# A change to a kernel

A Trainium2 kernel in Tile. Each change is traced through the code before it is run; then its result is given, and at the end why.

## The inputs

From the reference program:

~~~python
D_MODEL = 1024
BATCH = 1
SEQ = 1024
DEPTH = 1
CHUNK = 64
D_MIX = D_MODEL
D_A = D_MIX // 2
D_B = D_MIX - D_A
A_HEADS = 4
A_HEAD_DIM = D_A // A_HEADS
SGU_BLOCK = 128
B_HEADS = 4
B_V_DIM = D_B // B_HEADS
B_QK_DIM = B_V_DIM // 2
D_QK = B_HEADS * B_QK_DIM
QK_CONV = 4
D_FF = 2816
FFN_CONV = 3
LN_EPS = 1e-5
DEEPNORM_ALPHA = (2 * DEPTH) ** 0.25
DEEPNORM_BETA = (8 * DEPTH) ** -0.25
D_IN = 2 * D_A + 2 * D_QK + 2 * D_B + 2 * B_HEADS
SPLITS = [D_A, 2 * D_A, 2 * D_A + 2 * D_QK, 2 * D_A + 2 * D_QK + D_B,
          2 * D_A + 2 * D_QK + 2 * D_B, 2 * D_A + 2 * D_QK + 2 * D_B + B_HEADS]
kernel_name = 'hybrid_sgu_mlstm_deepnorm_encoder'
_first_inputs = setup_inputs
_narrow_inputs = setup_inputs
~~~

The reference program's inputs, by name, type and shape:

~~~text
x: float32 [1, 1024, 1024]
w_in: float32 [1, 1024, 2568]
b_igate: float32 [1, 4]
b_fgate: float32 [1, 4]
qk_conv_w: float32 [1, 4, 512]
qk_conv_b: float32 [1, 512]
sgu_w: float32 [1, 4, 128, 128]
sgu_b: float32 [1, 4, 128]
sgu_ln_g: float32 [1, 4, 128]
sgu_ln_b: float32 [1, 4, 128]
mh_norm_g: float32 [1, 4, 128]
w_out: float32 [1, 1024, 1024]
ln1_g: float32 [1, 1024]
ln1_b: float32 [1, 1024]
ffn_w_up: float32 [1, 1024, 5632]
ffn_conv_w: float32 [1, 3, 2816]
ffn_conv_b: float32 [1, 2816]
ffn_w_down: float32 [1, 2816, 1024]
ln2_g: float32 [1, 1024]
ln2_b: float32 [1, 1024]
~~~

## The kernel

This version passes the check below. Parts that the changes do not touch are left out, as marked.

~~~python
from contextlib import ExitStack
import concourse.bass as bass
import concourse.tile as tile
from concourse import mybir
from concourse._compat import with_exitstack
from concourse.masks import make_identity
F32 = mybir.dt.float32
F32R = mybir.dt.float32r
AF = mybir.ActivationFunctionType
ALU = mybir.AluOpType
PSUM = bass.MemoryType.PSUM
DRAM = bass.MemoryType.DRAM
P = 128
D = 1024
T = 1024
NT = T // P
NK = D // P
NF = 22
NC = NF // 2
H = 4
DK = 64
DV = 128
EPS = 1e-5
ALPHA = 2.0 ** 0.25
KSCALE = DK ** -0.5
NSW = 5
NWARM = 6
NRAW = 4
SLOT = 1040
@with_exitstack
def hybrid_encoder_layer(ctx, tc, xT, x, w_qk, w_vg, w_au, w_av, w_o, w_out, w_up, w_down,
# ... lines 32 to 34 left out
    pool = ctx.enter_context(tc.tile_pool(name="static", bufs=1))
    tmp = ctx.enter_context(tc.tile_pool(name="tmp", bufs=2))
    psum = ctx.enter_context(tc.tile_pool(name="psum", bufs=4, space=PSUM))
    dpool = ctx.enter_context(tc.tile_pool(name="dram", bufs=1, space=DRAM))
    XH = [pool.tile([P, NK, 512], F32R, name=f"XH{i}") for i in range(2)]
    XL = [pool.tile([P, NK, 512], F32R, name=f"XL{i}") for i in range(2)]
    WH = [pool.tile([P, SLOT], F32R, name=f"WH{i}") for i in range(NSW)]
    WL = [pool.tile([P, SLOT], F32R, name=f"WL{i}") for i in range(NSW)]
    RW = pool.tile([P, NRAW * SLOT // 2], F32, name="RW")
    RAW = [RW[:, i * (SLOT // 2):(i + 1) * (SLOT // 2)] for i in range(NRAW)]
    AP_ = [pool.tile([P, 2064], F32, name=f"AP{i}") for i in range(2)]
    ACC = [AP_[i // 2][:, (i % 2) * 1032:(i % 2) * 1032 + 1032] for i in range(4)]
    ACC += [pool.tile([P, 1032 if i < 6 else 1024], F32, name=f"ACC{i}") for i in range(4, 8)]
    QK, U = ACC[0:4], ACC[4:8]
    JJ = pool.tile([P, 2048], F32R, name="JJ")
    J = [JJ[:, i * 1024:(i + 1) * 1024] for i in range(2)]
    V = [pool.tile([P, 1032], F32, name=f"V{i}") for i in range(4)]
    late = {3: V[0], 9: V[2], 10: V[3]}
    fcw = pool.tile([P, 3 * NF], F32, name="fcw")
    fcb = pool.tile([P, NF], F32, name="fcb")
    gates = pool.tile([P, 2, NT, H], F32, name="gates")
    ectx, eright = ExitStack(), ExitStack()
    early = ectx.enter_context(tc.tile_pool(name="early", bufs=1))
    earlyr = eright.enter_context(tc.tile_pool(name="earlyr", bufs=1, side="right"))
    TXE = [early.tile([P, NK, 512], F32R, name=f"TXE{i}") for i in range(2)]
    T3E = earlyr.tile([P, 4, 512], F32R, name="T3E")
    mctx, rctx, fpool_r = ExitStack(), ExitStack(), ExitStack()
    def mmps(name="mm"):
        return psum.tile([P, 512], F32, name="mm")
    def smps():
        return psum.tile([P, 512], F32, name="sm")
    def split_hi(hi, src):
        nc.scalar.copy(hi, src)
    def split_lo(lo, src, hi):
        nc.vector.tensor_tensor(lo, src, hi.bitcast(F32), op=ALU.subtract)
    chunks = []
    def add(ap, n):
        chunks.append((ap, n))
        return len(chunks) - 1
# ... lines 74 to 80 left out
    NMIX = len(chunks)
# ... lines 82 to 95 left out
            return
        nc.sync.dma_start(raw, chunks[n][0][:, lo:hi])
        if n < 4 or n >= c_out[0]:
            split_hi(h, raw)
            split_lo(l, raw, h)
            return
        with tc.high_priority():
            split_hi(h, raw)
            split_lo(l, raw, h)
    def load(n):
        if n < NMIX and callable(chunks[n][0]):
            chunks[n][0](n)
        elif n < NMIX:
            cols = chunks[n][1]
            load_part(n, 0, cols // 2)
            load_part(n, cols // 2, cols)
        else:
            prep(2 * n)
    ASEQ = [(p, j) for p in range(2) for j in ("S2", "S3", "A22", "S1", "S4")]
    asrc = {}
    def au_raw(p):
        return (V[2], V[3]) if p else (RW[:, 0:1024], RW[:, 1024:2048])
    def load_au_raw(p):
        for j in range(2):
            nc.sync.dma_start(au_raw(p)[j][:, 0:1024], w_au[2 * p + j])
    def load_as(i):
        for q in range(2):
            p, name = ASEQ[2 * i + q]
            if name == "S2":
                a11, a12, a21, a22 = (t[:, j * 512:(j + 1) * 512] for t in au_raw(p) for j in range(2))
                if p == 0:
                    load_au_raw(0)
                s3 = U[3][:, p * 512:(p + 1) * 512]
                nc.vector.tensor_tensor(s3, a11, a21, op=ALU.subtract)
                nc.vector.tensor_tensor(a21, a21, a22, op=ALU.add)
                nc.vector.tensor_tensor(a11, a21, a11, op=ALU.subtract)
                nc.vector.tensor_tensor(a12, a12, a11, op=ALU.subtract)
                asrc.update(S2=a11, S3=s3, A22=a22, S1=a21, S4=a12)
            split(2 * (c_as[0] + i) + q, asrc[name])
    VPRODS = ("P2", "P1", "P5", "P6", "P3", "P7", "P4")
    nvr = 0
    def load_vg(j):
        name = VPRODS[j]
        def raw_vg(f, k, i, dst=None):
            nonlocal nvr
            if dst is None:
                dst = RAW[nvr % 2]
                nvr += 1
            nc.sync.dma_start(dst, w_vg[f, k, :, i * 520:(i + 1) * 520])
            return dst
        for i in range(2):
            ch = RAW[2 + i]
            if name == "P2":
                src = raw_vg(0, 1, i)
            elif name == "P1":
                src = raw_vg(0, 0, i)
            elif name == "P5":
                src = raw_vg(1, 0, i, ch)
                nc.vector.tensor_tensor(ch, ch, raw_vg(1, 1, i), op=ALU.add)
            elif name == "P6":
                src = ch
                nc.vector.tensor_tensor(ch, ch, raw_vg(0, 0, i), op=ALU.subtract)
            elif name == "P3":
                src = raw_vg(0, 1, i)
                nc.vector.tensor_tensor(src, src, ch, op=ALU.subtract)
            elif name == "P7":
                src, other = raw_vg(0, 0, i), raw_vg(1, 0, i)
                nc.vector.tensor_tensor(src, src, other, op=ALU.subtract)
            else:
                src = raw_vg(1, 1, i)
            n = c_vg[j] % NSW
            wh, wl = (w[n][:, i * 520:(i + 1) * 520] for w in (WH, WL))
            split_hi(wh, src)
            split_lo(wl, src, wh)
    def elem(e, n=1):
        s_, o = (e // 2) % NSW, (e % 2) * 512
        return WH[s_][:, o:o + n * 512], WL[s_][:, o:o + n * 512]
    EARLY = 3
    SEQ = [(p, j) for p in range(EARLY) for j in (0, 1)] + [(p, j) for p in range(EARLY) for j in range(2, 7)]
    SEQ += [(p, j) for p in range(EARLY, NF) for j in range(7)]
    POS = {pj: E0 + i for i, pj in enumerate(SEQ)}
    GU = RW[:, 0:2048]
    def raw_of(p, j, n=1):
        if j in (0, 1):
            return (late[3] if p == 1 else RW)[:, j * 512:(j + n) * 512]
        if j == 6:
            return RW[:, 1536:2048]
        return AP_[0][:, (j - 2) * 512:(j - 2 + n) * 512]
    def load_up(p, parts=(0, 1)):
        for i in parts:
            nc.sync.dma_start(GU[:, i * 1024:(i + 1) * 1024], w_up[p, i])
    def sums(p):
        a11, a12, s2, s1, s3, s4, a22 = (raw_of(p, j) for j in range(7))
        a21 = RW[:, 1024:1536]
        nc.vector.tensor_tensor(s1, a21, a22, op=ALU.add)
        nc.vector.tensor_tensor(s2, s1, a11, op=ALU.subtract)
        nc.vector.tensor_tensor(s3, a11, a21, op=ALU.subtract)
        nc.vector.tensor_tensor(s4, a12, s2, op=ALU.subtract)
    def runs(s, left=False):
        if s >= 7 * NC:
            return []
        if s == 7 * NC - 1:
            return [(s, 1)] if left else []
        return [(s, 2)] if s // NC == (s + 1) // NC else [(s, 1), (s + 1, 1)]
    PRODS = ("P2", "P1", "P5", "P6", "P3", "P7", "P4")
    TSRC = {"P1": (0, 0), "P5": (0, 1), "P6": (1, 1), "P3": (1, 1), "P7": (0, 0), "P2": (1, 0), "P4": (1, 0)}
    wdn = w_down.rearrange("(c q p) d -> q p c d", q=2, p=P)
    TR = [late[9][:, 0:1024], late[10][:, 0:1024], RW[:, 0:1024], RW[:, 1024:2048]]
    ntr = 0
    def load_t(dst, name, c, n):
        q, hf = TSRC[name]
        nc.sync.dma_start(dst, wdn[q][:, c:c + n, hf * 512:hf * 512 + 512])
    def prep_t(s, n):
        nonlocal ntr
        name, c = PRODS[s // NC], s % NC
        ch = chain[0][:, c * 512:(c + n) * 512] if chain else None
        if name == "P1":
            raw = ch
        else:
            raw = TR[ntr % 4][:, 0:n * 512]
            ntr += 1
        load_t(raw.rearrange("p (c d) -> p c d", c=n), name, c, n)
        if name in ("P5", "P6", "P7", "P4"):
            if name in ("P5", "P6"):
                nc.vector.tensor_tensor(ch, raw, ch, op=ALU.subtract)
                raw = ch
            elif name == "P7":
                nc.vector.tensor_tensor(raw, ch, raw, op=ALU.subtract)
            else:
                nc.vector.tensor_tensor(raw, raw, ch, op=ALU.subtract)
        wh, wl = t_op(s, n)
        split_hi(wh, raw)
        split_lo(wl, raw, wh)
    def t_op(s, n=1):
        return (JJ[:, 0:512], JJ[:, 512:1024]) if s == 7 * NC - 1 else elem(E1 + s, n)
    chain = []
    def split(e, src, n=1):
        wh, wl = elem(e, n)
        split_hi(wh, src)
        split_lo(wl, src, wh)
    def prep(e):
        if e >= E1:
            for s, n in runs(e - E1):
                prep_t(s, n)
            return
        i = e - E0
        two = SEQ[i:i + 2]
        if i == 0:
            load_up(0)
        if two[0][0] == two[1][0] and two[0][1] in (0, 2, 3, 4):
            p, j = two[0]
            if j == 2 and p > 0:
                sums(p)
            split(e, raw_of(p, j, 2), 2)
            return
        for q, (p, j) in enumerate(two):
            if j == 2 and p > 0:
                sums(p)
            split(e + q, raw_of(p, j))
            if j == 6 and p + 1 < NF:
                load_up(p + 1)
    def done_elem(e):
        if e % 2 == 1:
            prep(e - 1 + 2 * NSW)
    def done(n):
        if n + NSW < NMIX + 3:
            load(n + NSW)
    def wv(n, a):
        return (WH[n % NSW][:, 0:chunks[n][1]].rearrange("p (a b) -> p a b", a=a),
                WL[n % NSW][:, 0:chunks[n][1]].rearrange("p (a b) -> p a b", a=a))
    nc.vector.memset(ACC[3][:, 0:P], 0.0)
    warm = smps()
    for _ in range(NWARM):
        nc.tensor.matmul(warm[:, 0:P], ACC[3][:, 0:P], ACC[3][:, 0:P], start=True, stop=True)
    def load_x(k, hf, stage):
        raw = stage[k // 2][:, (k % 2) * 512:(k % 2) * 512 + 512]
        nc.sync.dma_start(raw, xT[k * P:(k + 1) * P, hf * 512:(hf + 1) * 512])
        if k == 0 and hf == 0:
            nc.vector.tensor_copy(XH[hf][:, k, :], raw)
        else:
            split_hi(XH[hf][:, k, :], raw)
        split_lo(XL[hf][:, k, :], raw, XH[hf][:, k, :])
    for k in range(NK):
        o = (k % 2) * 512
# ... lines 280 to 286 left out
    ident = pool.tile([P, P], F32, name="ident")
    make_identity(nc, ident)
    negh = pool.tile([P, H], F32, name="negh")
    nc.gpsimd.memset(negh, -0.5)
    qkcw = pool.tile([P, 16], F32, name="qkcw")
    nc.sync.dma_start(qkcw, qk_cw)
    qkcb = pool.tile([P, 4], F32, name="qkcb")
    nc.sync.dma_start(qkcb, qk_cb)
    gbias = pool.tile([P, 2, H], F32, name="gbias")
    nc.sync.dma_start(gbias[:, 0, :], b_i.partition_broadcast(P))
    nc.sync.dma_start(gbias[:, 1, :], b_f.partition_broadcast(P))
    sgb = pool.tile([P, 2, H], F32, name="sgb")
    nc.sync.dma_start(sgb[:, 0, :], sgu_g)
    nc.sync.dma_start(sgb[:, 1, :], sgu_be)
    def rstd_of(var, n):
        ve = tmp.tile([P, n], F32, name=f"ve{n}")
        nc.vector.tensor_scalar(ve, var, EPS, None, op0=ALU.add)
        rs = tmp.tile([P, n], F32, name=f"rs{n}")
        nc.gpsimd.tensor_tensor(rs, ve, negh[:, 0:n], op=ALU.pow)
        return rs
    for f in range(4):
        nc.gpsimd.memset(QK[f][:, 0:3], 0.0)
    def mm3(ps, lh, ll, rh, rl, first, last, more=False):
        nc.tensor.matmul(ps, lh, rh, start=first, stop=False, skip_group_check=more)
        nc.tensor.matmul(ps, lh, rl, start=False, stop=False, skip_group_check=more)
        nc.tensor.matmul(ps, ll, rh, start=False, stop=last, skip_group_check=more)
    XOPE = {"B11": (XH[0][:, 0:4, :], XL[0][:, 0:4, :]), "B21": (XH[0][:, 4:8, :], XL[0][:, 4:8, :]),
# ... lines 314 to 316 left out
    def split_to(xop, k, src):
        s3 = src[:, 0:1024].rearrange("p (k t) -> p k t", k=2)
        split_hi(xop[0][:, k:k + 2, :], s3)
        split_lo(xop[1][:, k:k + 2, :], s3, xop[0][:, k:k + 2, :])
    def x_sums(i):
        b11, b21, b12, b22 = U[i][:, 0:1024], U[2 + i][:, 0:1024], V[i][:, 0:1024], V[2 + i][:, 0:1024]
        nc.vector.tensor_tensor(b22, b22, b12, op=ALU.subtract)
        split_to(XOPE["T3"], 2 * i, b22)
        nc.vector.tensor_tensor(b12, b12, b11, op=ALU.subtract)
        nc.vector.tensor_tensor(b11, b22, b11, op=ALU.add)
        split_to(XOPE["T2"], 2 * i, b11)
        nc.vector.tensor_tensor(b21, b21, b11, op=ALU.subtract)
        split_to(XOPE["T4"], 2 * i, b21)
    ps4 = [mmps() for _ in range(4)]
    for k in range(NK):
        wh, wl = wv(c_qk[k // 2], 2)
# ... lines 333 to 337 left out
    for f in range(4):
        fs = slice(f * P, (f + 1) * P)
        ps = mmps()
        for k in range(NK):
            wh, wl = wv(c_qk[k // 2], 2)
# ... lines 343 to 346 left out
        for o in (0, 512):
            ct = tmp.tile([P, 512], F32, name="t2", bufs=4)
# ... lines 349 to 359 left out
    uv = [s_[:, 0:1024].rearrange("p (c h i) -> p c h i", c=2, h=H) for s_ in U]
    def u_out(f, hf, src):
        for i in range(2):
            nc.scalar.activation(uv[2 * hf + i][:, :, f, :], src[:, i * 256:(i + 1) * 256].rearrange("p (c t) -> p c t", c=2), AF.Gelu)
    def a_product(ps, e, name, first):
        wh, wl = (w.rearrange("p (k f) -> p k f", k=4) for w in elem(e))
        xh, xl = XOPE[name]
        for k in range(4):
            mm3(ps, wh[:, k, :], wl[:, k, :], xh[:, k, :], xl[:, k, :], first and k == 0, k == 3, not first)
        if e % 2 == 1:
            done(e // 2)
    def half():
        return tmp.tile([P, 512], F32, name="t2", bufs=4)
    ab = []
    for p in range(2):
        A, B, c11 = mmps(), smps(), half()
        ab.append(A)
        a_product(A, 2 * c_au[p], "B11", True)
# ... lines 378 to 381 left out
    for p in range(2):
        A, B, c12, z = ab[p], smps(), half(), half()
        e = 2 * c_as[0] + 5 * p
        a_product(A, e, "T2", False)
# ... lines 386 to 397 left out
    for i in (0, 1, 2, 3):
        nc.gpsimd.memset(vaug[i][:, :, :, DV:DV + 1], 1.0)
    def xs(t):
        ts_ = slice((t % 4) * P, (t % 4 + 1) * P)
        return XH[t // 4][:, :, ts_], XL[t // 4][:, :, ts_]
    def token_major(cset, t, width, ngrp, pss, last=NT - 1, between=None):
        xh, xl = xs(t)
        for k in range(NK):
            if k == 2 and between:
                between()
            wh, wl = wv(cset[k // 2], 2)
            for lhs, rhs, i in ((xh, wh, 0), (xh, wl, 1), (xl, wh, 2)):
                for g in range(ngrp):
                    nc.tensor.matmul(pss[g][:, 0:width], lhs[:, k, :], rhs[:, k % 2, g * width:(g + 1) * width],
                                     start=(k == 0 and i == 0), stop=(k == NK - 1 and i == 2))
            if t == last and k % 2 == 1:
                done(cset[k // 2])
    def v_product(name, bank, first):
        n = c_vg[VPRODS.index(name)]
        wh, wl = (w[n % NSW][:, 0:1040].rearrange("p (k f) -> p k f", k=4) for w in (WH, WL))
        xh, xl = XOPE[VOP[name]]
        for t in range(4):
            ts_ = slice(t * P, (t + 1) * P)
            for k in range(4):
                mm3(bank[t][:, 0:260], xh[:, k, ts_], xl[:, k, ts_], wh[:, k, :], wl[:, k, :], first and k == 0, k == 3, not first)
        done(n)
    VOP = {"P1": "B11", "P2": "B21", "P3": "B22", "P4": "T4", "P5": "T1", "P6": "T2", "P7": "T3"}
    def v_take(bank, th, g, fresh):
        for i in range(4):
            t = 4 * th + i
            v = vaug[t // 2][:, t % 2, 2 * g:2 * g + 2, 0:DV]
            new = bank[i][:, 0:256].rearrange("p (h d) -> p h d", h=2)
            if fresh:
                nc.scalar.copy(v, new)
            else:
                nc.vector.tensor_tensor(v, v, new, op=ALU.add)
            nc.vector.tensor_tensor(gates[:, g, t, :], bank[i][:, 256:260], gbias[:, g, :] if fresh else gates[:, g, t, :], op=ALU.add)
    A, B = [mmps() for _ in range(4)], [smps() for _ in range(4)]
    v_product("P2", B, True)
# ... lines 437 to 439 left out
    B = [smps() for _ in range(4)]
# ... lines 441 to 457 left out
    mix = mctx.enter_context(tc.tile_pool(name="mix", bufs=1, reuse_waits="tile"))
    mtmp = rctx.enter_context(tc.tile_pool(name="mtmp", bufs=2, side="right", reuse_waits="tile"))
    Y = [mix.tile([P, 1024], F32, name=f"Y{i}") for i in range(2)]
    M = [mix.tile([P, 1024], F32, name=f"M{i}") for i in range(2)]
    SC = mix.tile([P, 1024], F32, name="SC")
    mhg = mix.tile([P, 512], F32, name="mhg")
    nc.sync.dma_start(mhg, mh_g.partition_broadcast(P))
    swT = SC[:, 0:512].rearrange("p (h i) -> p h i", h=H)
    nc.sync.dma_start(SC[:, 0:512], sgu_wT)
    nc.gpsimd.memset(swT[64:128, :, 0:64], 0.0)
    sbb = SC[:, 512:1024]
    nc.sync.dma_start(sbb, sgu_b.partition_broadcast(P))
    ones = mix.tile([P, P], F32, name="ones")
    nc.gpsimd.memset(ones, 1.0)
    R = NT * H
    g0 = M[1]
    def gt(i):
        return g0[0:R, i * P:(i + 1) * P]
    ge = mix.tile([R, 4], F32, name="ge")
    rows = mix.tile([P, 2 * R], F32, name="rows")
    mrow = mix.tile([P, R + H], F32, name="mrow")
    dec = mix.tile([P, R], F32, name="dec")
    decp = mix.tile([P, NT, 2], F32, name="decp")
    dg = mix.tile([R, 2, R], F32, name="dg")
    mcol = mix.tile([R, 2], F32, name="mcol")
    scr = dpool.tile([2, NT, H, P], F32, name="scr")
    x1d = dpool.tile([NT, P, D], F32, name="x1d")
    sd = dpool.tile([7, NC, P, 512], F32, name="sd")
    ctok = mix.tile([P, 3, NT, H], F32, name="ctok")
# ... lines 487 to 489 left out
    wib = [mix.tile([P, 4, 2, P], F32, name=f"wib{i}") for i in range(2)]
    def gates_0():
        tp = smps()
        for g in range(2):
            nc.tensor.transpose(tp[0:R, g * P:(g + 1) * P], gates[:, g, :, :].rearrange("p c h -> p (c h)"), ident)
# ... lines 495 to 510 left out
    def gates_1():
        hp = smps()
        nc.tensor.matmul(hp[:, 0:R], bend.broadcast_to([R, P]), ident[0:R, 0:R], start=True, stop=True)
        nc.tensor.matmul(hp[:, R:2 * R], ge[:, 0:1].broadcast_to([R, P]), ident[0:R, 0:R], start=True, stop=True)
        nc.vector.tensor_copy(rows, hp[:, 0:2 * R])
        nc.vector.memset(mrow[:, 0:H], 0.0)
        ar = rows[:, 0:R].rearrange("p (c h) -> p c h", h=H)
        gr = rows[:, R:2 * R].rearrange("p (c h) -> p c h", h=H)
        mo = mrow[:, H:H + R].rearrange("p (c h) -> p c h", h=H)
        for h in range(H):
            nc.vector.tensor_tensor_scan(mo[:, :, h], ar[:, :, h], gr[:, :, h], 0.0, op0=ALU.add, op1=ALU.max)
        nc.vector.tensor_tensor(dec, rows[:, 0:R], mrow[:, 0:R], op=ALU.add)
        nc.vector.tensor_tensor(dec, dec, mrow[:, H:H + R], op=ALU.subtract)
# ... lines 524 to 538 left out
    def gates_2():
        tp2 = smps()
        for i, s_ in enumerate((uu, bm, kv)):
            nc.tensor.transpose(tp2[:, i * R:(i + 1) * R], s_, ident[0:R, 0:R])
        nc.vector.tensor_copy(ctok.rearrange("p a c h -> p (a c h)"), tp2[:, 0:3 * R])
        for i in range(2):
            for q in range(2):
                for f in range(2):
                    nc.sync.dma_start(wib[i][q * 64:(q + 1) * 64, :, f, :], scr[1, 4 * i:4 * i + 4, 2 * f + q, :].partition_broadcast(64))
    Cst = None
    yv = [s_[:, 0:1024].rearrange("p (c h d) -> p c h d", c=2, h=H) for s_ in (Y[0], Y[1], V[0], V[1])]
    def load_m(p):
        mt = M[p % 2][:, 0:1024]
        nc.sync.dma_start(mt, scr[0, 2 * p:2 * p + 2].rearrange("c h t -> (c h t)").partition_broadcast(P))
        m3 = mt.rearrange("p (a t) -> p a t", t=P)
        nc.gpsimd.affine_select(out=m3, in_=m3, pattern=[[0, 2 * H], [1, P]], compare_op=ALU.is_ge, fill=1.0e30,
                                base=0, channel_multiplier=-1)
    def exp_m(p):
        m3 = M[p % 2][:, 0:1024].rearrange("p (a t) -> p a t", t=P)
        for a in range(2 * H):
            nc.scalar.activation(m3[:, a, :], m3[:, a, :], AF.Exp, bias=ctok[:, 0, 2 * p + a // H, a % H:a % H + 1], scale=-1.0)
    stS, Cs = {}, {}
    def va_of(c):
        return vaug[c // 2][:, c % 2]
    def scores(c):
        cs = slice(c * P, (c + 1) * P)
        wt = M[(c // 2) % 2][:, 0:1024].rearrange("p (c f q t) -> p c f q t", c=2, f=2, q=2)[:, c % 2]
        st = []
        pss = [smps(), smps()]
        for f in range(2):
            for q in range(2):
                nc.tensor.matmul(pss[q][:, f * P:(f + 1) * P], QK[2 + f][q * 64:(q + 1) * 64, cs],
                                 QK[f][q * 64:(q + 1) * 64, cs], start=True, stop=True)
        for q in range(2):
            ps = pss[q]
            s_ = mtmp.tile([P, 2, P], F32, name=f"st{q}")
# ... lines 575 to 578 left out
        if c < NT - 1:
            ps = smps()
            for f in range(2):
                nc.tensor.transpose(ps[:, f * P:(f + 1) * P], QK[2 + f][:, cs], ident)
            kw = mtmp.tile([P, H, DK], F32, name="kw")
# ... lines 584 to 586 left out
        if c > 0:
            qw = mtmp.tile([P, 2, P], F32, name="qw")
            for f in range(2):
                nc.gpsimd.tensor_tensor(qw[:, f, :], QK[f][:, cs], wib[c // 4][:, c % 4, f, :], op=ALU.mult)
        if c % 2 == 1 and c // 2 + 2 < NT // 2:
            load_m(c // 2 + 2)
        stS[c] = (st, kw, qw)
    def outputs(c):
        st, kw, qw = stS.pop(c)
        va = va_of(c)
        if c < NT - 1:
            pu = smps()
            for f in range(2):
                for q in range(2):
                    nc.tensor.matmul(pu[q * 64:(q + 1) * 64, f * 129:(f + 1) * 129], kw[:, 2 * f + q, :], va[:, 2 * f + q, :],
                                     start=True, stop=True)
            Cn = Cs[c + 1] = mtmp.tile([P, 2, DV + 1], F32, name="Cst")
            for f in range(2):
                if c == 0:
                    nc.vector.tensor_copy(Cn[:, f, :], pu[:, f * 129:(f + 1) * 129])
                else:
                    nc.vector.scalar_tensor_tensor(Cn[:, f, :], Cs[c][:, f, :], decp[:, c, f:f + 1], pu[:, f * 129:(f + 1) * 129],
                                                   op0=ALU.mult, op1=ALU.add)
        den = tmp.tile([P, 2, 2], F32, name="den")
        bst = tmp.tile([P, H, 6], F32, name="bst")
        mv = tmp.tile([P, H, 2], F32, name="mv")
        nums = [mmps(), mmps()]
        for f in range(2):
            fo = slice(f * 129, (f + 1) * 129)
# ... lines 616 to 631 left out
        rr = tmp.tile([P, H], F32, name="rr")
        nc.vector.tensor_tensor(rr, den4, ctok[:, 1, c, :], op=ALU.max)
        nc.vector.reciprocal(rr, rr)
        ff = tmp.tile([P, H], F32, name="ff")
# ... lines 636 to 640 left out
    def finish(c):
        mv, rr, rs = fin.pop(c)
        ff = tmp.tile([P, H], F32, name="ff")
        nc.vector.tensor_tensor(ff, rs, rr, op=ALU.mult)
        nb = tmp.tile([P, H], F32, name="nb")
        nc.vector.scalar_tensor_tensor(nb, mv[:, :, 0], -1.0, ff, op0=ALU.mult, op1=ALU.mult)
        for h in range(H):
            y = yv[c // 2][:, c % 2, h, :]
            nc.scalar.activation(y, y, AF.Identity, bias=nb[:, h:h + 1], scale=ff[:, h:h + 1])
    unit = 0
    FIRST = 5
# ... lines 652 to 674 left out
    def gated(c):
        vg = vgs.pop(c)
        pg = smps()
        for h in range(H):
            nc.tensor.matmul(pg[:, h * P:(h + 1) * P], vg[:, h, :], swT[:, h, :], start=True, stop=True)
        sv = vg.rearrange("p h d -> p (h d)")
        for h in range(H):
            hs = slice(h * P, (h + 1) * P)
            nc.vector.scalar_tensor_tensor(sv[:, hs], pg[:, hs], sgb[:, 0, h:h + 1], sbb[:, hs], op0=ALU.mult, op1=ALU.add)
        uc = uv[c // 2][:, c % 2].rearrange("p h i -> p (h i)")
        nc.vector.tensor_tensor(uc, uc, sv, op=ALU.mult)
    vgs, vst = {}, {}
    def vnorm(c):
        vg, (mv, rs) = vgs[c], vst.pop(c)
        for h in range(H):
            nc.vector.tensor_scalar(vg[:, h, :], vg[:, h, :], mv[:, h, 0:1], rs[:, h:h + 1], op0=ALU.subtract, op1=ALU.mult)
    def gate_bias():
        pr = smps()
        nc.tensor.matmul(pr, ones, swT.rearrange("p h i -> p (h i)"), start=True, stop=True)
        for h in range(H):
            hs = slice(h * P, (h + 1) * P)
            nc.vector.scalar_tensor_tensor(sbb[:, hs], pr[:, hs], sgb[:, 1, h:h + 1], sbb[:, hs], op0=ALU.mult, op1=ALU.add)
    for c in range(NT):
        ps = mmps()
        token_major(c_av, c, 512, 1, [ps], between=mlstm_step if c == 0 else None)
        if c == 0:
            gate_bias()
# ... lines 702 to 706 left out
        vg = vgs[c] = tmp.tile([P, H, P], F32, name="t2", bufs=4)
        nc.scalar.activation(vg.rearrange("p h d -> p (h d)"), ps, AF.Gelu)
        bst = tmp.tile([P, H, 6], F32, name="bst2")
        mv = tmp.tile([P, H, 2], F32, name="mv2")
# ... lines 711 to 714 left out
    WX = [[w[0].rearrange("p k t -> p (k t)")[:, j * 1024:(j + 1) * 1024] for j in range(4)] for w in (XH, XL)]
    def load_wx(j):
        nonlocal nraw
        for hf in range(2):
            cs = slice(hf * 512, hf * 512 + 512)
            raw = RAW[nraw % NRAW][:, 0:512]
            nraw += 1
            nc.sync.dma_start(raw, w_out[(4 + j) * P:(5 + j) * P, cs])
            split_hi(WX[0][j][:, cs], raw)
            split_lo(WX[1][j][:, cs], raw, WX[0][j][:, cs])
    for t in range(NT):
        ps = mmps()
        if t >= 4:
            load_wx(t - 4)
# ... lines 729 to 734 left out
        og = tmp.tile([P, 512], F32, name="t2", bufs=4)
        nc.scalar.activation(og, ps, AF.Sigmoid)
        yc = yv[t // 2][:, t % 2].rearrange("p h d -> p (h d)")
        nc.vector.tensor_tensor(yc, yc, og, op=ALU.mult)
        nc.gpsimd.tensor_tensor(yc, yc, mhg, op=ALU.mult)
    rctx.close()
    jp = fpool_r.enter_context(tc.tile_pool(name="jp", bufs=1, side="right", reuse_waits="tile"))
    T3L = jp.tile([P, 4, 512], F32R, name="T3L")
    J += [T3L.rearrange("p k t -> p (k t)")[:, i * 1024:(i + 1) * 1024] for i in range(2)]
    acc = [a[:, 0:1024] for a in ACC]
    def yj(i):
        return J[i % 4][:, 0:512], J[i % 4][:, 512:1024]
    def prep_y(t):
        ya, yb = yj(2 * t), yj(2 * t + 1)
        src = uv[t // 2][:, t % 2].rearrange("p h i -> p (h i)")
        split_hi(ya[0], src)
        split_lo(ya[1], src, ya[0])
        pt = smps()
        for h in range(H):
            nc.tensor.transpose(pt[:, h * P:(h + 1) * P], yv[t // 2][:, t % 2, h, :], ident)
        split_hi(yb[0], pt)
        split_lo(yb[1], pt, yb[0])
        return ya, yb
    def proj(t, ys, pss, ks_):
        for k in ks_:
            yh, yl = ys[k // 4]
            if k < 4:
                wh, wl = WH[c_out[k] % NSW], WL[c_out[k] % NSW]
            else:
                wh, wl = WX[0][k - 4], WX[1][k - 4]
            ks = slice((k % 4) * P, (k % 4 + 1) * P)
# ... lines 766 to 769 left out
            if t == NT - 1 and k < 4:
                done(c_out[k])
    lng = [late[9][:, 0:1024], late[10][:, 0:1024]]
    nc.sync.dma_start(lng[0], ln1_g.partition_broadcast(P))
    nc.sync.dma_start(lng[1], ln1_b.partition_broadcast(P))
    def moments(bst):
        mv = tmp.tile([P, 2], F32, name="lmv")
        nc.vector.bn_aggr(mv, bst.rearrange("p a b -> p (a b)"))
        return mv
    def shift_of(mv, rs):
        nb = tmp.tile([P, 1], F32, name="lnb")
        nc.vector.tensor_scalar(nb, mv[:, 0:1], rs, -1.0, op0=ALU.mult, op1=ALU.mult)
        return nb
    def ln_dve(a, lng, mv):
        rs = rstd_of(mv[:, 1:2], 1)
        nc.vector.scalar_tensor_tensor(a, a, mv[:, 0:1], lng[0], op0=ALU.subtract, op1=ALU.mult)
        nc.vector.scalar_tensor_tensor(a, a, rs, lng[1], op0=ALU.mult, op1=ALU.add)
    def normalise(t, rs, nb):
        nc.scalar.activation(acc[t], acc[t], AF.Identity, bias=nb, scale=rs)
    XOP = {"B11": (XH[1][:, 0:4, :], XL[1][:, 0:4, :]), "B21": (XH[1][:, 4:8, :], XL[1][:, 4:8, :]),
           "T1": (XH[0][:, 0:4, :], XL[0][:, 0:4, :]), "B22": (XH[0][:, 4:8, :], XL[0][:, 4:8, :])}
    late_puts = {"TX": [], "X1": [], "T3": []}
    def x1T(t):
        ts_ = slice((t % 4) * P, (t % 4 + 1) * P)
        raw = acc[t] if t < NT - 1 else lng[0]
        a3 = raw.rearrange("p (k t) -> p k t", k=NK)
        for g in range(2):
            pt = smps()
            for i in range(4):
                k = g * 4 + i
                nc.tensor.transpose(pt[:, i * P:(i + 1) * P], acc[t][:, k * P:(k + 1) * P], ident)
            nc.scalar.copy(raw[:, g * 512:(g + 1) * 512], pt)
        def put(xh, xl, src):
            split_hi(xh[:, :, ts_], src)
            split_lo(xl[:, :, ts_], src, xh[:, :, ts_])
        if t < 4:
            put(XH[1], XL[1], a3)
            return
        b3 = acc[t - 4].rearrange("p (k t) -> p k t", k=NK)
        t3 = tmp.tile([P, 512], F32, name="t2", bufs=4).rearrange("p (k t) -> p k t", k=4)
        nc.vector.tensor_tensor(t3, a3[:, 4:8, :], a3[:, 0:4, :], op=ALU.subtract)
        nc.vector.tensor_tensor(a3[:, 0:4, :], a3[:, 0:4, :], b3[:, 0:4, :], op=ALU.subtract)
        nc.vector.tensor_tensor(b3[:, 0:4, :], a3[:, 4:8, :], a3[:, 0:4, :], op=ALU.subtract)
        nc.vector.tensor_tensor(b3[:, 4:8, :], b3[:, 4:8, :], b3[:, 0:4, :], op=ALU.subtract)
        late_puts["TX"].append(lambda: put(*TX24, b3))
        late_puts["X1"].append(lambda: put(XH[0], XL[0], a3))
        late_puts["T3"].append(lambda: put(*XOP["T3"], t3))
    def puts(kind):
        for f in late_puts[kind]:
            f()
        late_puts[kind].clear()
    ys = prep_y(0)
    for t in range(NT):
        nc.sync.dma_start(acc[t], x[t * P:(t + 1) * P, :])
        pss = [mmps(), mmps()]
        if t == NT - 1:
            nc.sync.dma_start(late[3][:, 0:1024], w_up[1, 0])
            sums(0)
            load_up(2, (0,))
        proj(t, ys, pss, range(4))
        nys = prep_y(t + 1) if t < NT - 1 else None
        if t == NT - 2:
            mctx.close()
            fctx = ExitStack()
            ffn = fctx.enter_context(tc.tile_pool(name="ffn", bufs=1, reuse_waits="tile"))
            TX24 = [ffn.tile([P, NK, 512], F32R, name=f"TX{i}") for i in range(2)]
            XOP.update(T2=[w[:, 0:4, :] for w in TX24], T4=[w[:, 4:8, :] for w in TX24],
                       T3=(JJ.rearrange("p (k t) -> p k t", k=4), T3L))
        if t >= NT - 2:
            puts("TX")
        proj(t, ys, pss, (4, 5))
        if t >= 1:
            x1T(t - 1)
        if t >= NT - 2:
            puts("TX")
        proj(t, ys, pss, (6, 7))
        ys = nys
        with tc.high_priority() if t == NT - 1 else ExitStack():
            bst = tmp.tile([P, 2, 6], F32, name="lst2")
            for g in range(2):
                a = acc[t][:, g * 512:(g + 1) * 512]
                nc.vector.scalar_tensor_tensor(a, a, ALPHA, pss[g], op0=ALU.mult, op1=ALU.add)
                nc.vector.bn_stats(bst[:, g, :], a)
            ln_dve(acc[t], lng, moments(bst))
        nc.sync.dma_start(x1d[t], acc[t])
    puts("X1")
    GR, Z = [V[1], ACC[4], ACC[5]], [V[0][:, 0:512], V[0][:, 512:1024]]
    nc.sync.dma_start(fcw, f_cw)
    nc.sync.dma_start(fcb, f_cb)
    for g in GR:
        nc.gpsimd.memset(g[:, 0:2], 0.0)
    def product(ps, e, name, first):
        wh, wl = (w.rearrange("p (k f) -> p k f", k=4) for w in elem(e))
        xh, xl = XOP[name]
        for k in range(4):
            mm3(ps, wh[:, k, :], wl[:, k, :], xh[:, k, :], xl[:, k, :], first and k == 0, k == 3, not first)
        done_elem(e)
    banks = {}
    def first_products(p):
        gr = GR[p % 3]
        A, B = mmps(), smps()
        banks[p] = A
        product(A, POS[p, 0], "B11", True)
        nc.scalar.copy(gr[:, 2:514], A)
        product(B, POS[p, 1], "B21", True)
        nc.vector.tensor_tensor(gr[:, 2:514], gr[:, 2:514], B, op=ALU.add)
    def conv(p, hf):
        gr, o = GR[p % 3], hf * 512
        ct = tmp.tile([P, 512], F32, name="t2", bufs=4)
        nc.scalar.activation(ct, gr[:, 2 + o:514 + o], AF.Identity, bias=fcb[:, p:p + 1], scale=fcw[:, 3 * p + 2:3 * p + 3])
        for j in (1, 0):
            nc.vector.scalar_tensor_tensor(ct, gr[:, o + j:o + j + 512], fcw[:, 3 * p + j:3 * p + j + 1], ct,
                                           op0=ALU.mult, op1=ALU.add)
        nc.scalar.activation(ct, ct, AF.Gelu)
        return ct
    def other_products(p):
        gr, z, A, C = GR[p % 3], Z[p % 2], banks.pop(p), mmps()
        product(A, POS[p, 2], "T2", False)
        nc.scalar.copy(gr[:, 514:1026], A)
        product(C, POS[p, 3], "T1", True)
        nc.scalar.copy(z, C)
        h0 = conv(p, 0)
        product(A, POS[p, 4], "T3", False)
        nc.vector.tensor_tensor(z, z, A, op=ALU.add)
        product(C, POS[p, 5], "B22", False)
        nc.vector.tensor_tensor(gr[:, 514:1026], gr[:, 514:1026], C, op=ALU.add)
        h1 = conv(p, 1)
        c = p // 2
        e0, e1 = (AP_[1][:, (c % 2) * 1024 + i * 512:(c % 2) * 1024 + i * 512 + 512] for i in range(2))
        if p % 2 == 0:
            nc.vector.tensor_tensor(e1, h1, z, op=ALU.mult)
            product(A, POS[p, 6], "T4", False)
            nc.vector.tensor_tensor(e0, h0, A, op=ALU.mult)
            put_s("P1", c, e0)
            nc.vector.tensor_tensor(SB["P7"], e0, e1, op=ALU.subtract)
            put_s("P7", c, SB["P7"])
            return
        nc.vector.tensor_tensor(h1, h1, z, op=ALU.mult)
        put_s("P4", c, h1)
        nc.vector.tensor_tensor(SB["P5"], e1, h1, op=ALU.add)
        put_s("P5", c, SB["P5"])
        nc.vector.tensor_tensor(SB["P6"], SB["P5"], e0, op=ALU.subtract)
        put_s("P6", c, SB["P6"])
        product(A, POS[p, 6], "T4", False)
        nc.vector.tensor_tensor(h0, h0, A, op=ALU.mult)
        put_s("P2", c, h0)
        nc.vector.tensor_tensor(SB["P3"], h0, SB["P6"], op=ALU.subtract)
        put_s("P3", c, SB["P3"])
    SB = {n: ACC[6 + i // 2][:, (i % 2) * 512:(i % 2) * 512 + 512] for i, n in enumerate(("P5", "P6", "P7", "P3"))}
    def put_s(name, c, src):
        nc.sync.dma_start(sd[PRODS.index(name), c], src)
    nsr = 0
    def s_slot(s, n):
        return tuple(x[1 - s % 16 // 8][:, s % 8:s % 8 + n, :] for x in (XH, XL))
    def load_s(s0):
        nonlocal nsr
        for s, n in runs(s0, True):
            raw = SR[nsr % len(SR)][:, 0:n * 512].rearrange("p (c t) -> p c t", c=n)
            nsr += 1
            nc.sync.dma_start(raw, sd[s // NC, s % NC:s % NC + n].rearrange("c p t -> p c t"))
            sh, sl = s_slot(s, n)
            split_hi(sh, raw)
            split_lo(sl, raw, sh)
    def step(j, c, bank, t, first, cols=slice(0, 512)):
        s = j * NC + c
        th, tl = t_op(s)
        sh, sl = (w[:, 0, t * P:(t + 1) * P] for w in s_slot(s, 1))
        mm3(bank[:, cols], sh, sl, th[:, cols], tl[:, cols], first and c == 0, c == NC - 1, not first)
    def done_step(j, c):
        s = j * NC + c
        done_elem(E1 + s)
        if s % 2 == 1:
            load_s(s + 15)
    HEAD = 2
    def down_product(name, bank, first, between=None):
        j = PRODS.index(name)
        for c in range(NC if name != "P4" else HEAD):
            if c == 4 and between:
                between()
            for t in range(4 if name != "P4" else 3):
                step(j, c, bank[t], t, first)
            if name != "P7" or c < NC - 1:
                done_step(j, c)
    def take(bank, rows, col, fresh):
        for t in range(4):
            a = acc[rows * 4 + t][:, col * 512:col * 512 + 512]
            if fresh:
                nc.vector.scalar_tensor_tensor(a, a, ALPHA, bank[t], op0=ALU.mult, op1=ALU.add)
            else:
                nc.vector.tensor_tensor(a, a, bank[t], op=ALU.add)
    def half_stats(rows, col):
        for t in range(rows * 4, rows * 4 + 4):
            nc.vector.bn_stats(LS[:, t, col, :], acc[t][:, col * 512:col * 512 + 512])
    def moments_of(t, n):
        mv = tmp.tile([P, 2], F32, name="lmv")
        nc.vector.bn_aggr(mv, LS[:, t, 0:n, :].rearrange("p a b -> p (a b)"))
        return mv
    def affine(t, eng, queue):
        nc.vector.tensor_tensor(acc[t], acc[t], lng[0], op=ALU.mult)
        eng.tensor_tensor(acc[t], acc[t], lng[1], op=ALU.add)
        queue.dma_start(out[t * P:(t + 1) * P, :], acc[t])
    def centre(t):
        mv = moments_of(t, 2)
        rs = rstd_of(mv[:, 1:2], 1)
        normalise(t, rs, shift_of(mv, rs))
    def down_all():
        def fetch(rows, col):
            for t in range(rows * 4, rows * 4 + 4):
                nc.sync.dma_start(acc[t][:, col * 512:col * 512 + 512], x1d[t, :, col * 512:col * 512 + 512])
        A, C = [mmps() for _ in range(4)], [smps() for _ in range(4)]
        down_product("P2", C, True, lambda: fetch(0, 0))
        take(C, 0, 0, True)
        down_product("P1", A, True, lambda: fetch(1, 1))
        take(A, 0, 0, False)
        half_stats(0, 0)
        C = [smps() for _ in range(4)]
        down_product("P5", C, True, lambda: fetch(0, 1))
        take(C, 1, 1, True)
        down_product("P6", A, False, lambda: fetch(1, 0))
        take(A, 0, 1, True)
        down_product("P3", C, False)
        take(C, 0, 1, False)
        half_stats(0, 1)
        for t in range(4):
            centre(t)
            affine(t, nc.vector, nc.sync)
        down_product("P7", A, False)
        prep_t(7 * NC - 1, 1)
        C = [smps() for _ in range(4)]
        with tc.manual_schedule():
            down_end(A, C)
    def down_end(A, C):
        j = PRODS.index("P4")
        done_step(j - 1, NC - 1)
        take(A, 1, 1, False)
        down_product("P4", C, True)
        half_stats(1, 1)
        take(A, 1, 0, True)
        for t in range(3):
            for c in range(HEAD, NC):
                step(j, c, C[t], t, True)
            if t == 2:
                affine(5, nc.vector, nc.sync)
            a = acc[4 + t][:, 0:512]
            nc.vector.tensor_tensor(a, a, C[t], op=ALU.add)
            nc.vector.bn_stats(LS[:, 4 + t, 0, :], a)
            centre(4 + t)
            if t == 1:
                affine(4, nc.vector, nc.sync)
                gp = [mmps(), mmps()]
                for i in range(2):
                    nc.scalar.copy(gp[i], lng[0][:, i * 512:(i + 1) * 512])
        t, a = NT - 1, acc[NT - 1]
        for i, (cols, bank) in enumerate(((slice(0, 256), C[3]), (slice(256, 512), mmps()))):
            for c in range(NC):
                step(j, c, bank, 3, True, cols)
            if i == 1:
                affine(6, nc.vector, nc.sync)
            nc.vector.tensor_tensor(a[:, cols], a[:, cols], bank[:, cols], op=ALU.add)
            nc.vector.bn_stats(LS[:, t, 2 * i, :], a[:, cols])
        mv = moments_of(t, 3)
        rs = rstd_of(mv[:, 1:2], 1)
        for i in range(2):
            ai = a[:, i * 512:(i + 1) * 512]
            nc.vector.scalar_tensor_tensor(ai, ai, mv[:, 0:1], gp[i], op0=ALU.subtract, op1=ALU.mult)
        for (lo, hi), q in zip(((0, 640), (640, 1024)), (nc.scalar, nc.sync)):
            nc.vector.scalar_tensor_tensor(a[:, lo:hi], a[:, lo:hi], rs, lng[1][:, lo:hi], op0=ALU.mult, op1=ALU.add)
            q.dma_start(out[t * P:(t + 1) * P, lo:hi], a[:, lo:hi])
    for e in range(E0 + 6, E0 + 2 * NSW, 2):
        prep(e)
    first_products(0)
    with tc.high_priority():
        x1T(NT - 1)
        puts("TX")
        puts("X1")
    first_products(1)
    puts("T3")
    first_products(2)
    for p in range(NF):
        if p >= EARLY:
            first_products(p)
        if p == NF - 1:
            SR = [AP_[0][:, i * 1024:(i + 1) * 1024] for i in range(2)]
            for s in range(0, 8, 2):
                load_s(s)
        other_products(p)
    fctx.close()
    fpool_r.close()
    dn = ctx.enter_context(tc.tile_pool(name="dn", bufs=1, reuse_waits="tile"))
    SR = [dn.tile([P, 1024], F32, name=f"SR{i}") for i in range(3)]
    chain.append(dn.tile([P, NC * 512], F32, name="chain"))
    lng = [dn.tile([P, 1024], F32, name=f"LN{i}") for i in range(2)]
    LS = dn.tile([P, NT, 3, 6], F32, name="LS")
    for s in range(8, 16, 2):
        load_s(s)
    nc.sync.dma_start(lng[0], ln2_g.partition_broadcast(P))
    nc.sync.dma_start(lng[1], ln2_b.partition_broadcast(P))
    down_all()
def kernel(**inputs):
    import numpy as np
    import concourse.bacc as bacc
    from concourse.bass_utils import run_bass_kernel_spmd
    c = np.ascontiguousarray
    x = c(inputs["x"][0])
    w_in = inputs["w_in"][0]
    w_k = w_in.reshape(NK, P, -1)
    def pairs(cols):
        w = w_k[:, :, cols]
        return c(w.reshape(4, 2, P, -1).transpose(0, 2, 1, 3).reshape(4, P, -1))
    vg_cols = np.concatenate([np.arange(1536, 1792), np.arange(2560, 2564), np.arange(1792, 2048), np.arange(2564, 2568)])
    arrays = {
        "xT": c(x.T),
        "x": x,
        "w_qk": pairs(slice(1024, 1536)),
        "w_vg": c(w_k[:, :, vg_cols].reshape(2, 4, P, 2, 260).transpose(3, 0, 2, 1, 4).reshape(2, 2, P, 1040)),
        "w_au": c(w_k[:, :, 0:512].reshape(NK, P, 4, P).transpose(2, 1, 0, 3).reshape(4, P, NK * P)),
        "w_av": pairs(slice(512, 1024)),
        "w_o": pairs(slice(2048, 2560)),
        "w_out": c(inputs["w_out"][0]),
        "w_up": c(inputs["ffn_w_up"][0].reshape(NK, P, 2, NF, P).transpose(3, 2, 1, 0, 4).reshape(NF, 2, P, NK * P)),
        "w_down": c(inputs["ffn_w_down"][0]),
        "b_i": c(inputs["b_igate"][0]),
        "b_f": c(inputs["b_fgate"][0]),
        "qk_cw": c(inputs["qk_conv_w"][0].reshape(4, 4, P).transpose(2, 1, 0).reshape(P, 16)),
        "qk_cb": c(inputs["qk_conv_b"][0].reshape(4, P).T),
        "sgu_wT": c(inputs["sgu_w"][0].transpose(2, 0, 1).reshape(P, 512)),
        "sgu_b": c(inputs["sgu_b"][0].reshape(512)),
        "sgu_g": c(inputs["sgu_ln_g"][0].T),
        "sgu_be": c(inputs["sgu_ln_b"][0].T),
        "mh_g": c(inputs["mh_norm_g"][0].reshape(512)),
        "ln1_g": c(inputs["ln1_g"][0]),
        "ln1_b": c(inputs["ln1_b"][0]),
        "ln2_g": c(inputs["ln2_g"][0]),
        "ln2_b": c(inputs["ln2_b"][0]),
        "f_cw": c(inputs["ffn_conv_w"][0].reshape(3, NF, P).transpose(2, 1, 0).reshape(P, 3 * NF)),
        "f_cb": c(inputs["ffn_conv_b"][0].reshape(NF, P).T),
    }
    nc = bacc.Bacc("TRN2", target_bir_lowering=False, num_devices=1, dynamic_dma_scratch_size=1024)
    aps = {n: nc.dram_tensor(f"in_{n}_dram", a.shape, mybir.dt.from_np(a.dtype), kind="ExternalInput").ap()
           for n, a in arrays.items()}
    out = nc.dram_tensor("out_0_dram", (T, D), F32, kind="ExternalOutput").ap()
    with tile.TileContext(nc) as tc:
        hybrid_encoder_layer(tc, out=out, **aps)
    r = run_bass_kernel_spmd(nc, [{f"in_{n}_dram": a for n, a in arrays.items()}], core_ids=[0])
    return r.results[0]["out_0_dram"].reshape(1, T, D)
~~~

## The check

Each version is built for the chip and then run in the instruction-level simulator with its race detector on. The run must end, and the outputs must be finite and agree with the reference within bounds. A version can fail by a data race, a semaphore race, a deadlock, NaN or inf, wrong values, a read of memory that it has not written, or a refusal by the build. The simulator fills memory that was never written with NaN and refuses most reads of bytes that still belong to an earlier tile. Tile gives a tile its slot at its first write; tiles of one tag take their slots in the order in which the code first writes them, while other ready work may be reordered; a deadlock over slots is found when the kernel is built.

## Change 1, to the kernel above

~~~diff
--- before.py
+++ after.py
@@ -170,14 +170,14 @@
     def elem(e, n=1):
         s_, o = (e // 2) % NSW, (e % 2) * 512
         return WH[s_][:, o:o + n * 512], WL[s_][:, o:o + n * 512]
-    EARLY = 3
+    EARLY = 4
     SEQ = [(p, j) for p in range(EARLY) for j in (0, 1)] + [(p, j) for p in range(EARLY) for j in range(2, 7)]
     SEQ += [(p, j) for p in range(EARLY, NF) for j in range(7)]
     POS = {pj: E0 + i for i, pj in enumerate(SEQ)}
     GU = RW[:, 0:2048]
     def raw_of(p, j, n=1):
         if j in (0, 1):
-            return (late[3] if p == 1 else RW)[:, j * 512:(j + n) * 512]
+            return (late[3] if p == 1 else late[10] if p == 3 else RW)[:, j * 512:(j + n) * 512]
         if j == 6:
             return RW[:, 1536:2048]
         return AP_[0][:, (j - 2) * 512:(j - 2 + n) * 512]
@@ -853,10 +853,10 @@
             ln_dve(acc[t], lng, moments(bst))
         nc.sync.dma_start(x1d[t], acc[t])
     puts("X1")
-    GR, Z = [V[1], ACC[4], ACC[5]], [V[0][:, 0:512], V[0][:, 512:1024]]
+    GR, Z = [V[1], ACC[4], ACC[5], V[2]], [V[0][:, 0:512], V[0][:, 512:1024]]
     nc.sync.dma_start(fcw, f_cw)
     nc.sync.dma_start(fcb, f_cb)
-    for g in GR:
+    for g in GR[:3]:
         nc.gpsimd.memset(g[:, 0:2], 0.0)
     def product(ps, e, name, first):
         wh, wl = (w.rearrange("p (k f) -> p k f", k=4) for w in elem(e))
@@ -866,7 +866,7 @@
         done_elem(e)
     banks = {}
     def first_products(p):
-        gr = GR[p % 3]
+        gr = GR[p % 4]
         A, B = mmps(), smps()
         banks[p] = A
         product(A, POS[p, 0], "B11", True)
@@ -874,7 +874,7 @@
         product(B, POS[p, 1], "B21", True)
         nc.vector.tensor_tensor(gr[:, 2:514], gr[:, 2:514], B, op=ALU.add)
     def conv(p, hf):
-        gr, o = GR[p % 3], hf * 512
+        gr, o = GR[p % 4], hf * 512
         ct = tmp.tile([P, 512], F32, name="t2", bufs=4)
         nc.scalar.activation(ct, gr[:, 2 + o:514 + o], AF.Identity, bias=fcb[:, p:p + 1], scale=fcw[:, 3 * p + 2:3 * p + 3])
         for j in (1, 0):
@@ -883,7 +883,7 @@
         nc.scalar.activation(ct, ct, AF.Gelu)
         return ct
     def other_products(p):
-        gr, z, A, C = GR[p % 3], Z[p % 2], banks.pop(p), mmps()
+        gr, z, A, C = GR[p % 4], Z[p % 2], banks.pop(p), smps()
         product(A, POS[p, 2], "T2", False)
         nc.scalar.copy(gr[:, 514:1026], A)
         product(C, POS[p, 3], "T1", True)
@@ -1035,6 +1035,7 @@
         for (lo, hi), q in zip(((0, 640), (640, 1024)), (nc.scalar, nc.sync)):
             nc.vector.scalar_tensor_tensor(a[:, lo:hi], a[:, lo:hi], rs, lng[1][:, lo:hi], op0=ALU.mult, op1=ALU.add)
             q.dma_start(out[t * P:(t + 1) * P, lo:hi], a[:, lo:hi])
+    nc.sync.dma_start(late[10][:, 0:1024], w_up[3, 0])
     for e in range(E0 + 6, E0 + 2 * NSW, 2):
         prep(e)
     first_products(0)
@@ -1045,6 +1046,8 @@
     first_products(1)
     puts("T3")
     first_products(2)
+    nc.gpsimd.memset(GR[3][:, 0:2], 0.0)
+    first_products(3)
     for p in range(NF):
         if p >= EARLY:
             first_products(p)
~~~

### Trace

1. The hunks in order.
- `EARLY = 4`: `SEQ` opens with (0,0),(0,1),(1,0),(1,1),(2,0),(2,1),(3,0),(3,1), then j = 2..6 for p = 0..3. `POS` shifts.
- `raw_of(3, 0/1)` reads `late[10]`, which is `V[3]`.
- `GR` gains `V[2]` (= `late[9]`); the first memset loop covers `GR[:3]`.
- `first_products`, `conv`, `other_products` index `GR[p % 4]`.
- `C` in `other_products` moves from tag "mm" to tag "sm". The pool has `bufs=4` per tag.
- A new DMA `w_up[3, 0]` into `late[10][:, 0:1024]` before the `prep` loop.
- A new memset of `GR[3][:, 0:2]` and `first_products(3)` after `first_products(2)`.

2. Which `prep` calls cover the new `SEQ`? `done(n)` loads while `n + NSW < NMIX + 3`, so loads NMIX..NMIX+2 give `prep(2n)`. E0 is set in left-out lines; the loop starting at `E0 + 6` is consistent with i = 0, 2, 4 coming from those three loads.
- i=0: `load_up(0)`, split of (0,0),(0,1) from RW.
- i=2: p=1 from `late[3]`.
- i=4: p=2 from `RW[:, 0:1024]`.
- i=6, in the loop: now (3,0),(3,1), same p, j=0, so `split(e, raw_of(3,0,2), 2)` reads `V[3][:, 0:1024]`, written just above by the new DMA.
- i=8: (0,2),(0,3), p=0, no `sums`, reads `AP_[0]` filled by `sums(0)` at t=7.

The first reads of the new positions all have a writer.

3. Does the new DMA destroy live data in `V[3]`? `lng = [late[9][:, 0:1024], late[10][:, 0:1024]]`, so `V[3]` holds `ln1_b`. Its last reader is `ln_dve(acc[7], ...)` in the t loop, before the new DMA in code order, and Tile orders the write after that read. `x1T(NT - 1)` uses `lng[0]` (= `V[2]`) as `raw`, not `lng[1]`. `TR[1]` is also `late[10]`, written only by `prep_t` at e ≥ E1, long after the split at i=6. Nothing live is lost.

4. Does `GR[3] = V[2]` collide with `x1T(7)`? `x1T(7)` writes `lng[0]`, reads it in the subtractions and in `puts("X1")` as `a3`. All of that sits inside the `high_priority` block, ahead of the new memset. `puts("T3")` reads `t3`, a "t2" tile, and runs earlier as well. The memset then clears columns 0:2, and `first_products(3)` writes 2:514. `V[2]` has 1032 columns, enough for 514:1026. GpSimd memsets SBUF, a legal operand, and its neighbours on that engine touch other tiles.

5. Does `TR[0]` (= `V[2]`) get overwritten while `GR[3]` is live? `GR[3]` serves p = 3, 7, 11, 15, 19. `SEQ` has 154 entries and `done_elem(e)` preps `e + 9`. `prep_t` starts when i + 9 ≥ 154, so i ≥ 145. For p ≥ 4 the index is 7p + j, so 145 is (20,5). The conv for p=19 is finished in code order by then, assuming E1 = E0 + 154 as the left-out definition suggests. p=20 and p=21 use `GR[0]` and `GR[1]`. The zero columns of `GR[3]` stay intact through p=19, since writes start at column 2.

6. Do the raw weights arrive in RW before each `sums(p)`? The indices are (0,2..6) = 8..12, (1,2..6) = 13..17, (2,·) = 18..22, (3,·) = 23..27, (4,0..6) = 28..34.
- i=10: (0,4),(0,5), j=4, paired split from `AP_[0]` columns 1024:2048.
- i=12: (0,6),(1,2). The split of `RW[:, 1536:2048]` takes p=0's a22, as `load_up(2, (0,))` only touched 0:1024. Then `load_up(1)`, `sums(1)` with a11 from `late[3]`, then the split.
- i=12 is issued from `done_elem` of i=3, inside `first_products(1)`. `sums(1)` reads `V[0]` there, before `Z` in `V[0]` is first written in `other_products(0)`.
- i=14: (1,3),(1,4), paired, `AP_[0]` columns 512:1536.
- i=16: (1,5),(1,6). j=5 is not in (0,2,3,4), so single splits, then `load_up(2)`.
- i=18: (2,2),(2,3), `sums(2)` on RW holding p=2, paired. i=20: paired.
- i=22: (2,6),(3,2): split, `load_up(3)`, `sums(3)` with a11, a12 from `V[3]` (still `w_up[3,0]`), a21, a22 from RW.
- i=24: (3,3),(3,4) paired. i=26: (3,5),(3,6), then `load_up(4)`.
- i=28: (4,0),(4,1) paired from RW. i=30: `sums(4)`. i=32: paired. i=34: (4,6),(5,0), with `load_up(5)` between them. i=36: (5,1),(5,2), j=1, singles with `sums(5)`.
- Last: p=21 starts at 147, odd like p=5; i=152 is (21,5),(21,6) with no further load.

`sums(p)` overwrites `AP_[0]` only after the j=2..5 splits of p-1. Every paired split starts at an even element, filling columns 0:1024 of one slot.

7. Is each weight slot consumed before it is refilled? The products run in `SEQ` order: first products 0..7, then `other_products(0..3)` at 8..27, then p=4 onward. `prep(e + 9)` refills the slot of e-1 and e after both products. The ring of five slots is respected.

8. The "mm" tag, 4 slots. `A` for p = 0..3 are four live tiles. `pss` of t=7 is released by reads that precede them. `other_products(0)` no longer needs an "mm" tile, so it can run with all four held. `first_products(4)` first writes its `A` after `other_products(0..3)` in code, and those release A0..A3 at `tensor_tensor(e0, h0, A)` or `tensor_tensor(h0, h0, A)`. Had `C` stayed on "mm" a fifth tile would be needed; the `smps()` change removes that need.

9. The "sm" tag, 4 slots. `B` is released at the add in `first_products`. `C` is written by "T1" with `first=True`, accumulated by "B22", and released at `tensor_tensor(gr[:, 514:1026], ..., C)`. Tiles are written in the order B0, two `pt`, B1, B2, B3, C0..C3, B4, C4, and each one's last reader depends only on earlier code. Both tags give [P, 512] fp32 tiles of one bank each, eight in total, unchanged. `C` opens with `start=True` in its own bank, so it clears no bits of `A`; the Trainium skill, PSUM — Partial Sum Buffer, confines the clearing to the bank holding the output.

10. Are the operands ready for `first_products(3)`? It reads `XOP["B11"]` and `XOP["B21"]` in `XH[1]`, `XL[1]`, put for t = 0..3 in the loop. `SB` uses `ACC[6]`, `ACC[7]`, and `load_s` at p=21 follows code order; neither overlaps `V[2]` or `V[3]`. SBUF does not grow.

11. Weighing. No fault follows from the printed lines. The riskiest new accesses are the reuse of `V[2]` as `GR[3]`, closed by placing its memset after `puts("X1")` and by `prep_t` starting at (20,5), and the four held "mm" tiles, closed by `C = smps()`. Remaining doubt lies in the left-out E0 and E1 definitions. The version is expected to pass.

Verdict before the run: it passes the check (chance of passing: 88 in 100).

### Result

The version passed the check. It also gave the right result on a Trainium2 chip.

## Why change 1 passed

A near version deadlocked:

~~~text
DeadlockException: Deadlock detected!
Tile mm_3570 (needed by I-3584, InstMatmult from kernel.py::310) is waiting for a slot of tag 'mm' (without tag= or offset=, a tile's tag is its name) of pool 'psum' (bufs=4); all of that tag's slots are held by mm_3407, mm_3458, mm_3505, mm_3536.
If the tiles on a line above must be live at the same time, raise bufs= for their tag or give some of them another tag.
  line 1114, in kernel: with tile.TileContext(nc) as tc:
~~~

From that version to this one:

~~~diff
--- before.py
+++ after.py
@@ -884,5 +884,5 @@
         return ct
     def other_products(p):
-        gr, z, A, C = GR[p % 4], Z[p % 2], banks.pop(p), mmps()
+        gr, z, A, C = GR[p % 4], Z[p % 2], banks.pop(p), smps()
         product(A, POS[p, 2], "T2", False)
         nc.scalar.copy(gr[:, 514:1026], A)
@@ -1036,4 +1036,5 @@
             nc.vector.scalar_tensor_tensor(a[:, lo:hi], a[:, lo:hi], rs, lng[1][:, lo:hi], op0=ALU.mult, op1=ALU.add)
             q.dma_start(out[t * P:(t + 1) * P, lo:hi], a[:, lo:hi])
+    nc.sync.dma_start(late[10][:, 0:1024], w_up[3, 0])
     for e in range(E0 + 6, E0 + 2 * NSW, 2):
         prep(e)
@@ -1045,5 +1046,4 @@
     first_products(1)
     puts("T3")
-    nc.sync.dma_start(late[10][:, 0:1024], w_up[3, 0])
     first_products(2)
     nc.gpsimd.memset(GR[3][:, 0:2], 0.0)
~~~

The change holds at the "mm" tag of the `psum` pool, which has `bufs=4`. With `EARLY = 4`, `first_products` runs for p = 0 to 3 before any `other_products`, and each call keeps its `A = mmps()` in `banks`. All four slots are then held. `A` of p = 0 is last read at `nc.vector.tensor_tensor(e0, h0, A, op=ALU.mult)`, near the end of `other_products(0)`.

In the near version `C` still came from `mmps()`, so `product(C, POS[p, 3], "T1", True)` needed a fifth slot. No `A` could be freed first: `nc.vector.tensor_tensor(z, z, A, op=ALU.add)` reads `A` and needs `nc.scalar.copy(z, C)`, which needs the "T1" product. The message reports a matmul waiting for tag 'mm' with mm_3407, mm_3458, mm_3505 and mm_3536 holding every slot. These are likely the four `A` tiles, and mm_3570 is likely `C` of p = 0; the message does not give the variables. The build found this deadlock, so no program existed.

The rule comes from the message: tiles of one tag that must be live together cannot outnumber `bufs`. The earlier kernel had `mmps()` there too, protected by `EARLY = 3`: three `A` tiles plus `C` make four. The line `C = smps()` removes the deadlock, since each `B` frees its "sm" slot at the add in `first_products`. The other difference, the load of `w_up[3, 0]` moved ahead of the `prep` loop, touches no PSUM tile and is not in the message; it puts the write of `late[10]` before the split of (3,0),(3,1) that reads it.

The trace in hindsight. Step 8 decided it: four `A` tiles fill the "mm" tag, and `C` on `mmps()` would need a fifth slot, which matches the near version's message. Steps 2 and 5 rested on left-out lines: step 2 on E0 putting i = 0, 2, 4 in the loads NMIX to NMIX+2, step 5 on E1 = E0 + 154. The pass in the simulator and the right result on the chip settle both doubts for these inputs: `prep` covers the new `SEQ`, and `TR[0]` does not overwrite live data in `GR[3]`.

To carry over. When a change deepens a look-ahead so that more PSUM accumulators stay open across calls, count the tiles of each tag that are live at the deepest point, including those that the draining code must write before it frees one, and compare the count with `bufs`.
